# A change to a kernel

A Trainium2 kernel in raw Bass. Each change is traced through the code before it is run; then its result is given, and at the end why.

## The inputs

From the reference program:

~~~python
D_MODEL = 1024
BATCH = 1
SEQ = 256
DEPTH = 2
A_HEADS = 8
A_HEAD_DIM = 64
A_ROT_DIM = A_HEAD_DIM // 4
A_WIDTH = A_HEADS * A_HEAD_DIM
MOBA_BLOCK = 256
MOBA_TOPK = 3
MOBA_Q_CHUNK = 16
B_HEADS = 8
B_NOPE_DIM = 64
B_ROPE_DIM = 32
B_QK_DIM = B_NOPE_DIM + B_ROPE_DIM
B_V_DIM = 64
B_WIDTH = B_HEADS * B_V_DIM
B_Q_RANK = 384
B_KV_RANK = 256
ATTN_Q_BLOCK = 128
ROPE_THETA = 500000.0
N_BRANCH = 2
EPS = 1e-6
NEG = -1e30
D_FF = 2816
N_EXPERTS = 8
EXPERT_TOPK = 2
N_DENSE = (DEPTH + 1) // 2
N_MOE = DEPTH // 2
IN_SPLITS = (A_WIDTH, A_WIDTH, A_WIDTH, B_Q_RANK, B_KV_RANK, B_ROPE_DIM, N_BRANCH * D_MODEL)
IN_WIDTH = sum(IN_SPLITS)
SPLIT_IDX = tuple(int(v) for v in np.cumsum(IN_SPLITS)[:-1])
kernel_name = "hybrid_moba_mla_gated_moe_block"
_drawn_inputs = setup_inputs
def setup_inputs(seed: int = 0) -> dict:
    key = jax.random.key(seed)
    ks = jax.random.split(key, 24)
    f32 = jnp.float32
    def w(k, shape, fan_in):
        return jax.random.normal(k, shape, f32) * (fan_in ** -0.5)
    def g(k, shape):
        return 1.0 + 0.1 * jax.random.normal(k, shape, f32)
    return {
        "x": jax.random.normal(ks[0], (BATCH, SEQ, D_MODEL), f32),
        "attn_norm": g(ks[1], (DEPTH, D_MODEL)),
        "w_in": w(ks[2], (DEPTH, D_MODEL, IN_WIDTH), D_MODEL),
        "moba_q_norm": g(ks[3], (DEPTH, A_HEAD_DIM)),
        "moba_k_norm": g(ks[4], (DEPTH, A_HEAD_DIM)),
        "mla_cq_norm": g(ks[5], (DEPTH, B_Q_RANK)),
        "w_uq": w(ks[6], (DEPTH, B_Q_RANK, B_HEADS * B_QK_DIM), B_Q_RANK),
        "mla_ckv_norm": g(ks[7], (DEPTH, B_KV_RANK)),
        "w_ukv": w(ks[8], (DEPTH, B_KV_RANK, B_HEADS * (B_NOPE_DIM + B_V_DIM)), B_KV_RANK),
        "mla_q_norm": g(ks[9], (DEPTH, B_QK_DIM)),
        "mla_k_norm": g(ks[10], (DEPTH, B_QK_DIM)),
        "w_branch_a": w(ks[11], (DEPTH, A_WIDTH, D_MODEL), A_WIDTH),
        "w_branch_b": w(ks[12], (DEPTH, B_WIDTH, D_MODEL), B_WIDTH),
        "w_out": w(ks[13], (DEPTH, D_MODEL, D_MODEL), D_MODEL),
        "ffn_norm": g(ks[14], (DEPTH, D_MODEL)),
        "dense_w_gate_up": w(ks[15], (N_DENSE, D_MODEL, 2 * D_FF), D_MODEL),
        "dense_w_down": w(ks[16], (N_DENSE, D_FF, D_MODEL), D_FF),
        "router_w": w(ks[17], (N_MOE, D_MODEL, N_EXPERTS), D_MODEL),
        "expert_w_gate_up": w(ks[18], (N_MOE, N_EXPERTS, D_MODEL, 2 * D_FF), D_MODEL),
        "expert_w_down": w(ks[19], (N_MOE, N_EXPERTS, D_FF, D_MODEL), D_FF),
    }
def setup_inputs(seed=0):
    import zlib
    import numpy as np
    out = dict(_drawn_inputs(seed))
    spreads = {}
    factors = {}
    for name, (base, spread) in spreads.items():
        noise = np.random.default_rng([zlib.crc32(name.encode()), seed]).standard_normal(out[name].shape)
        drawn = base * np.exp(spread * noise) if base else spread * noise
        out[name] = __import__('jax').numpy.asarray(drawn.astype(out[name].dtype))
    for name, factor in factors.items():
        out[name] = (out[name] * factor).astype(out[name].dtype)
    return out
~~~

## The kernel

This version passes the check below. Parts that the changes do not touch are left out, as marked.

~~~python
import math
from contextlib import ExitStack
import numpy as np
import concourse.bass as bass
from concourse import mybir
F32 = mybir.dt.float32
F32R = mybir.dt.float32r
I32 = mybir.dt.int32
ALU = mybir.AluOpType
ACT = mybir.ActivationFunctionType
AX_X = mybir.AxisListType.X
P = 128
D = 1024
T = 256
NT = T // P
DT = D // P
DEPTH = 2
# ... lines 18 to 21 left out
A_DIM, A_ROT = 64, 16
B_NOPE, B_ROT, B_V = 64, 32, 64
B_DIM = B_NOPE + B_ROT
WIDTH = HEADS * A_DIM
Q_RANK, KV_RANK = 384, 256
LOW = Q_RANK + KV_RANK + B_ROT
OFF_Q, OFF_K, OFF_V, OFF_LOW = 0, WIDTH, 2 * WIDTH, 3 * WIDTH
# ... lines 29 to 34 left out
CAP = 128
PASSES = -(-T // CAP)
ITEMS = NEXP * PASSES
SLOTS = 4
# ... lines 39 to 68 left out
class Tile:
    def __init__(self, bank, fill, free, done):
        self.bank, self.fill, self.free, self.done = bank, fill, free, done
    def at(self, i, fills, drains):
        return Tile(self.bank, i * fills + self.fill, i * drains + self.free, i * drains + self.done)
class Banks:
    def __init__(self, n):
        self.fills, self.drains, self.turn = [0] * n, [0] * n, 0
    def use(self, bank, evacs=1, fills=1):
        t = Tile(bank, self.fills[bank] + 1, self.drains[bank], self.drains[bank] + evacs)
        self.fills[bank] += fills
        self.drains[bank] += evacs
        return t
# ... lines 82 to 84 left out
class Slots:
# ... lines 86 to 88 left out
    def use(self, slot, dmas, tile_key=None):
        before = self.last[slot]
        self.loads[slot] += 16 * dmas
        if tile_key is None:
            self.frees[slot] += 1
            self.last[slot] = self.frees[slot]
        else:
            self.last[slot] = tile_key
        return slot, before, self.loads[slot]
def trunk(nc, a, out):
    banks, slots = Banks(8), Slots(SLOTS)
    MIX = ["low", "q", "k", "v", "up", "g0", "g1", "g2", "g3", "bra", "brb", "wo0", "wo1"]
# ... lines 101 to 108 left out
    def plan_mixer(l):
# ... lines 110 to 114 left out
            tile["cq", l, t] = banks.turns()
            tile["ckv", l, t] = banks.turns()
        for name in "qkv":
            for t in range(NT):
                tile[name, l, t] = banks.turns()
        for j, evacs in enumerate((2, 1, 2)):
            tile["lowT", l, j] = banks.turns(8, evacs)
        for t in range(NT):
            for half in range(2):
                tile["uq", l, t, half] = banks.turns()
        for t in range(NT):
            for half in range(2):
                tile["ukv", l, t, half] = banks.turns(8, 2)
        for hp in range(4):
            tile["aT", l, hp] = banks.turns()
        banks.turn = 3
        tile["s", l, 0] = banks.turns(4)
        for k in range(16):
            if k + 1 < 16:
                tile["s", l, k + 1] = banks.turns(4)
            tile["pT", l, k] = banks.turns(4)
            if k % 2 == 0:
                tile["gate", l, k // 2] = banks.use(4 + k // 2 % 2)
            if k in (6, 7):
                for h in range(4 * (k - 6), 4 * (k - 6) + 4):
                    tile["bT", l, h] = banks.turns(4)
            if k % 4 == 0:
                tile["y", l, k // 4] = banks.use(6 + k // 4 % 2)
            if k == 10:
                for j in range(2):
                    tile["yT", l, 0, j] = banks.turns(4)
        for j in range(2):
            tile["yT", l, 1, j] = banks.turns(4)
        for m in range(DT):
            tile["br", l, m] = banks.turns(6)
        for t in range(NT):
            for half in range(2):
                tile["wo", l, t, half] = banks.turns(8)
# ... lines 153 to 160 left out
    DENSE_GU = [banks.use(t, 1, 0) for t in range(NT)]
    DENSE_TURN = banks.use(2)
    for _ in range(NGROUP - 1):
        for t in range(NT):
            banks.use(t, 1, 0)
        banks.use(2)
    for t in range(NT):
        for half in range(2):
            tile["dense", t, half] = banks.use(4 + 2 * t + half, 1, 0)
    plan_mixer(1)
    tile["route"] = banks.use(0)
    tile["rank"] = banks.use(1, 1)
    EXP_SLOTS = [(1, 2, 3, 0)[j % 4] for j in range(NGROUP)]
    exp_before, exp_loads = list(slots.last), list(slots.loads)
# ... lines 175 to 181 stand in the diff
    for j in range(NGROUP):
        exp_tile["gu", j] = banks.use(j % 2, 1, 0)
# ... lines 184 to 190 stand in the diff
    EXP_DRAINS = [x - y for x, y in zip(banks.drains, base_drains)]
    UNITS = 6 * NGROUP
    UNIT = 1024
    def gu_at(j):
        return 0 if isinstance(j, int) and j == 0 else j * 6 - 2
    def dn_at(j):
        return UNITS - 2 if isinstance(j, int) and j == NGROUP - 1 else j * 6 + 8
# ... lines 198 to 203 stand in the diff
    def item_tile(i, *key):
        t = exp_tile[key]
        return t.at(i, EXP_FILLS[t.bank], EXP_DRAINS[t.bank])
    with ExitStack() as ctx:
        def sb(name, shape, dt=F32):
            return ctx.enter_context(nc.sbuf_tensor(name, shape, dt))
        def sem(name):
            return ctx.enter_context(nc.semaphore(name))
        ps = [ctx.enter_context(nc.psum_tensor(f"ps{b}", [P, 512], F32)) for b in range(8)]
        ring = [sb(f"ring{s}", [P, SLOT]) for s in range(SLOTS)]
        x = sb("x_res", [P, NT, D])
        h = sb("h_scaled", [P, NT, D])
        MIX_COLS = 20224
# ... lines 217 to 221 left out
        gcol_rows = sb("gcol_rows", [2 * (2 * DT + 5), P])
        gcol = sb("gcol", [P, 2 * (2 * DT + 5)])
        g_heads = sb("g_heads", [P, DEPTH, 2 * A_DIM + 2 * B_DIM])
# ... lines 225 to 227 left out
        mix_at, mix = placed("mix", [P, MIX_COLS])
# ... lines 229 to 244 left out
        low = mix[:, o_low:o_low + NT * LOW].rearrange("p (t c) -> p t c", t=NT)
        lowT = mix[:, o_low + NT * LOW:o_low + NT * LOW + 5 * T].rearrange("p (r c) -> p r c", r=5)
        y = mix[:, o_low:o_low + 2 * NT * WIDTH].rearrange("p (b t c) -> p b t c", b=2, t=NT)
        o_gate = part(2 * DT * T)
        gate = mix[:, o_gate:o_gate + 2 * DT * T].rearrange("p (m c) -> p m c", m=2 * DT)
        sq = [mix[:, o_gate + w * NT * HEADS * B_DIM:o_gate + (w + 1) * NT * HEADS * B_DIM] for w in range(2)]
        o_qka = part(2 * NT * WIDTH)
        qk_a = mix[:, o_qka:o_qka + 2 * NT * WIDTH].rearrange("p (w t c) -> p w t c", w=2, t=NT)
        yT = mix[:, o_qka:o_qka + 8 * T].rearrange("p (m c) -> p m c", m=8)
        o_v = part(2 * NT * WIDTH)
        v = mix[:, o_v:o_v + 2 * NT * WIDTH].rearrange("p (b t c) -> p b t c", b=2, t=NT)
        o_qkb = part(2 * NT * HEADS * B_DIM)
        qk_b = mix[:, o_qkb:o_qkb + 2 * NT * HEADS * B_DIM].rearrange("p (w t c) -> p w t c", w=2, t=NT)
        o_ta = part(4 * 4 * P)
        qkT_a = mix[:, o_ta:o_ta + 4 * 4 * P].rearrange("p (g c) -> p g c", g=4)
        o_tb = part(HEADS * 4 * P)
        qkT_b = mix[:, o_tb:o_tb + HEADS * 4 * P].rearrange("p (g c) -> p g c", g=HEADS)
        merged = mix[:, o_tb:o_tb + DT * T].rearrange("p (m c) -> p m c", m=DT)
        prod = mix[:, o_tb + DT * T:o_tb + DT * T + 4 * T].rearrange("p (b c) -> p b c", b=2)
# ... lines 264 to 267 left out
        pT = mix[:, o_low + 2 * NT * WIDTH:o_low + 2 * NT * WIDTH + 2 * 3 * P].rearrange("p (b c) -> p b c", b=2)
# ... lines 269 to 271 left out
        sg = mix[:, o:o + NT * GROUP].rearrange("p (t c) -> p t c", t=NT)
        o = part(NT * GROUP)
        hff = mix[:, o:o + NT * GROUP].rearrange("p (t c) -> p t c", t=NT)
        o = part(NT * CAP)
        sel = mix[:, o:o + NT * CAP].rearrange("p (t c) -> p t c", t=NT)
        o = part(4 * (ITEMS + 2))
        route = mix[:, o:o + 4 * (ITEMS + 2)].rearrange("p (q i) -> p q i", q=4)
        o = part(8)
        stage, stage_g = mix[:, o:o + 4], mix[:, o + 4:o + 8]
        o = part(16 * 8)
        r16 = [mix[:, o + 16 * j:o + 16 * j + 16].rearrange("p (t e) -> p t e", t=NT) for j in range(8)]
        o = part(2 * 128)
        r128 = [mix[:, o + 128 * j:o + 128 * j + 128].rearrange("p (t e j) -> p t e j", t=NT, e=NEXP) for j in range(2)]
        o = part(16)
        r2 = [mix[:, o + 2 * j:o + 2 * j + 2] for j in range(8)]
        at = [mix_at + 4 * top[0]]
        def sr(name, shape):
            t_ = nc.alloc_sbuf_tensor_at(name, shape, F32R, offset=at[0])
            at[0] += 4 * math.prod(shape[1:])
# ... lines 291 to 296 stand in the diff
        n_items = nc.alloc_sbuf_tensor_at("n_items", [1, 1], I32, offset=at[0])
        at[0] += 4
        assert at[0] <= mix_at + 4 * MIX_COLS, (at[0], mix_at + 4 * MIX_COLS)
        ye = [nc.alloc_sbuf_tensor_at(f"ye_{p_}", [CAP, D], F32R, offset=hT_at + 4 * D * n)
# ... lines 301 to 304 left out
        drained = [sem(f"bank{b}_drained") for b in range(8)]
        x_in = sem("x_in")
        const_in = sem("const_in")
        gain_in = sem("gain_in")
# ... lines 309 to 335 left out
        unit_used = sem("unit_used")
        turned_hi = sem("turned_hi")
        gathered_hi = sem("gathered_hi")
# ... lines 339 to 344 stand in the diff
        route_ready = sem("route_ready")
        items_known = sem("items_known")
        moe_zeroed = sem("moe_zeroed")
# ... lines 348 to 351 left out
        def view(b, *shape):
            n = math.prod(shape)
            flat = ps[b][:, 0:n]
            return flat if len(shape) == 1 else flat.rearrange("p (a c) -> p a c", a=shape[0])
        def w_view(slot, kts, cols, at=0):
# ... lines 357 to 367 stand in the diff
            def rows(ap):
                return ap.rearrange("(k p) c -> p k c", p=P)
            def until_free(slot, before):
                if isinstance(before, int):
                    sp.wait_ge(freed[slot], before)
                elif before == "dense":
                    sp.wait_ge(split_ready, UNITS)
                elif before is not None:
                    sp.wait_ge(filled[tile[before].bank], tile[before].fill)
            def load_mixer(l, names):
                w_in = a["w_in"][l]
                for name in names:
                    slot, before, _ = chunk[l, name]
                    until_free(slot, before)
                    if name == "up":
                        n = 3 * HEADS * B_DIM
                        parts = [(w_view(slot, 3, HEADS * B_DIM), rows(a["w_uq"][l])),
                                 (w_view(slot, 2, D, n), rows(a["w_ukv"][l]))]
                    elif name[:2] == "br":
                        w = a["w_branch_a"] if name == "bra" else a["w_branch_b"]
                        parts = [(w_view(slot, 4, D), rows(w[l]))]
                    elif name[:2] == "wo":
                        j = int(name[2])
                        parts = [(w_view(slot, 4, D), rows(a["w_out"][l, j * WIDTH:(j + 1) * WIDTH, :]))]
                    else:
                        at, n = {"low": (OFF_LOW, LOW), "q": (OFF_Q, WIDTH), "k": (OFF_K, WIDTH),
                                 "v": (OFF_V, WIDTH)}.get(name) or (OFF_GATE + WIDTH * int(name[1]), WIDTH)
                        parts = [(w_view(slot, DT, n), rows(w_in[:, at:at + n]))]
                    for dst, src in parts:
                        sp.dma_start(dst, src).then_inc(loaded[slot], 16)
            def load_gate_up(slot, gate_up, j):
                dst = ring[slot][:, 0:2 * GU].rearrange("p (k s c) -> p k s c", k=DT, s=2)
                for n in range(2):
                    sp.dma_start(dst[:, :, n, :], rows(gate_up[:, bass.ds(j * GROUP + n * DFF, GROUP)])).then_inc(
                        loaded[slot], 16)
            def load_down(slot, down, j):
# ... lines 404 to 410 stand in the diff
            load_gate_up(even, gu, 0)
            load_down(even, dn, 0)
            until_free(odd, dense_before[1])
            load_gate_up(odd, gu, 1)
            def split(n):
                sp.wait_ge(split_ready, n)
# ... lines 417 to 419 left out
            with sp.Fori(0, (NGROUP - 3) // 2) as i:
# ... lines 421 to 427 left out
            load_mixer(1, MIX)
            def load_experts(k):
                with sp.Fori(0 if k else 1, NEXP) as e:
                    load_expert(e, e + k * NEXP)
            def load_expert(e, item):
                gu, dn = a["expert_w_gate_up"][0, e], a["expert_w_down"][0, e]
                for j, slot in enumerate(EXP_SLOTS):
# ... lines 435 to 442 left out
                    else:
                        sp.wait_ge(split_ready, base + (gu_at(g) + 4))
                    load_gate_up(slot, gu, j)
                    if not fresh:
                        sp.wait_ge(split_ready, base + (dn_at(g) + 2))
# ... lines 448 to 450 left out
            sp.wait_ge(items_known, 1)
            n = sp.value_load(n_items[0:1, 0:1], min_val=NEXP, max_val=ITEMS)
            with sp.If(n > NEXP):
                for k in range(1, PASSES):
                    load_experts(k)
            last = item_tile(n, "scatter", 3)
            sp.wait_ge(drained[last.bank], last.done)
            sp.dma_start(out[0].rearrange("(t p) c -> p t c", p=P), x[:, :, :]).then_inc(out_done, 16)
            sp.wait_ge(out_done, 16)
        @block.tensor
        def _(pe):
            def fill(t):
                pe.wait_ge(drained[t.bank], t.free)
# ... lines 464 to 466 left out
            def evacuated(t):
                pe.wait_ge(drained[t.bank], t.done)
# ... lines 469 to 667 left out
            def split_unit(n, at):
                pe.wait_ge(split_ready, n + (at + 1))
# ... lines 670 to 744 left out
            def gather(n_sel, tiles, sel_tile):
                pe.wait_ge(sel_ready, n_sel)
                for g, t_ in enumerate(tiles):
                    fill(t_)
                    for j in range(4):
                        for t in range(NT):
                            last = pe.matmul(ps[t_.bank][:, j * CAP:(j + 1) * CAP],
# ... lines 752 to 758 left out
            def scatter(i):
                pe.wait_ge(ye_hi, i * 2 + 2)
                for t_ in prev_y(i):
                    evacuated(t_)
                evacuated(prev_selT(i - 1))
                for t in range(NT):
                    for half in range(2):
                        t_ = item_tile(i, "scatter", 2 * t + half)
                        fill(t_)
                        for n, part_ in enumerate(ye):
                            last = pe.matmul(ps[t_.bank][:, :], selT[:, t * P:(t + 1) * P],
                                             part_[:, half * 512:(half + 1) * 512], start=n == 0, stop=n == 1)
                        last.then_inc(filled[t_.bank], 1)
            def expert(i):
                n = (i + 1) * UNITS
# ... lines 774 to 790 stand in the diff
            mixer(0)
            dense()
            mixer(1)
            routing()
            pe.wait_ge(moe_zeroed, 1)
            for t_ in tile["y0"]:
# ... lines 797 to 805 stand in the diff
            n = pe.value_load(n_items[0:1, 0:1], min_val=NEXP, max_val=ITEMS)
            with pe.If(n > NEXP):
                with pe.Fori(NEXP, ITEMS) as i:
                    expert(i)
            scatter(n)
        @block.scalar
        def _(act):
# ... lines 813 to 827 stand in the diff
            def norm(n, l, gain_name, parts=False):
                for t in range(NT):
                    act.activation(h[:, t, :], x[:, t, :], ACT.Square, accum_out=ss_x[:, t:t + 1]).then_inc(norm_sq, 1)
                for dp in range(DT // 2) if parts else range(1, DT // 2, 2):
                    t_ = tile["hT", n, dp]
                    full(t_)
                    if parts:
                        for j in range(2):
                            act.mul(hT_parts[0][:, 2 * dp + j, :], view(t_.bank, 2, T)[:, j, :],
                                    gain(l, gain_name, 2 * dp + j)).then_inc(gathered_hi, 1)
                        continue
                    for j in range(2):
                        act.mul(hT[:, 2 * dp + j, :], view(t_.bank, 2, T)[:, j, :],
                                gain(l, gain_name, 2 * dp + j)).then_inc(drained[t_.bank], 1)
            def mixer(l):
                norm(2 * l, l, "attn")
                for t in range(NT):
                    for name, j, n, at in (("cq", 0, Q_RANK, 0), ("ckv", 1, KV_RANK, Q_RANK)):
                        t_ = tile[name, l, t]
                        full(t_)
                        c = 2 * t + j
                        act.activation(mix[:, o_gate + c * Q_RANK:o_gate + c * Q_RANK + n], ps[t_.bank][:, 0:n], ACT.Square,
                                       accum_out=ss_low[:, c:c + 1]).then_inc(low_sq, 1)
                        m = n if name == "cq" else LOW - Q_RANK
                        copy_out(low[:, t, at:at + m], t_, ps[t_.bank][:, 0:m])
                act.wait_ge(low_sq, 4 * (l + 1))
                for w, name in enumerate("qk"):
                    for t in range(NT):
                        t_ = tile[name, l, t]
                        full(t_)
# ... lines 858 to 861 left out
                for t in range(NT):
                    t_ = tile["v", l, t]
                    full(t_)
                    copy_out(v[:, 0, t, :], t_, ps[t_.bank][:, :])
                for j, rs in enumerate(((0, 1), (2,), (3, 4))):
                    t_ = tile["lowT", l, j]
                    full(t_)
                    for n, r in enumerate(rs):
                        g = gain(l, "cq", r) if r < 3 else gain(l, "ckv", r - 3)
                        act.mul(lowT[:, r, :], ps[t_.bank][:, n * T:(n + 1) * T], g).then_inc(drained[t_.bank], 1)
                act.wait_ge(sq_used, 4 * l + 1)
                n = HEADS * B_DIM // 2
                for t in range(NT):
                    for half in range(2):
                        t_ = tile["uq", l, t, half]
                        full(t_)
                        at = (2 * t + half) * n
                        last = act.activation(sq[0][:, at:at + n], ps[t_.bank][:, 0:n], ACT.Square)
# ... lines 880 to 892 left out
                for t in range(NT):
                    for half in range(2):
                        t_ = tile["ukv", l, t, half]
                        act.wait_ge(drained[t_.bank], t_.done)
# ... lines 897 to 935 left out
                for g in range(8):
                    t_ = tile["gate", l, g]
                    act.wait_ge(drained[t_.bank], t_.done)
# ... lines 939 to 942 left out
                for t in range(NT):
                    for half in range(2):
                        t_ = tile["wo", l, t, half]
                        act.wait_ge(drained[t_.bank], t_.done)
                norm(2 * l + 1, l, "ffn", l == 0)
# ... lines 948 to 953 left out
            def turned_y(l, b):
                for j in range(2):
                    t_ = tile["yT", l, b, j]
                    full(t_)
                    copy_out(yT[:, 4 * b + 2 * j:4 * b + 2 * j + 2, :], t_, view(t_.bank, 2, T))
            def copy_high(q, slot, before, load):
# ... lines 960 to 963 left out
                act.copy(w_hi[q][:, :], ring[slot][:, q * UNIT:(q + 1) * UNIT]).then_inc(hi_ready, 1)
# ... lines 965 to 968 left out
            def turned_high(t_, tiles):
                full(t_)
                act.copy(hffT[0][:, :, 0:tiles * P], view(t_.bank, 2, T)[:, :, 0:tiles * P]).then_inc(turned_hi, 1)
            def dense():
                def up(j, s, q, turn):
                    before = None if isinstance(j, int) and j == 0 else gu_at(j - 1) + q
                    load = (loaded[DENSE_SLOTS[s]], turn * 32 + (dense_loads[s] + 32))
                    copy_high(q, DENSE_SLOTS[s], before, load if q == 0 else None)
# ... lines 977 to 980 left out
                def step(j, s, turn, first=False, last=False):
                    if not first:
                        down(j - 1, 1 - s, turn)
                    if not last:
                        for q in range(3):
                            up(j + 1, 1 - s, q, turn + 1 if not first else 0)
                    silu([t_.at(j, 1, 1) for t_ in DENSE_GU], gu_at(j) + 4)
                    if not last:
                        up(j + 1, 1 - s, 3, turn)
                    turned_high(DENSE_TURN.at(j, 1, 1), NT)
                for q in range(4):
                    up(0, 0, q, 0)
# ... lines 993 to 996 left out
                step(NGROUP - 2, 1, (NGROUP - 3) // 2)
                step(NGROUP - 1, 0, (NGROUP - 3) // 2, last=True)
                down(NGROUP - 1, 0, NGROUP // 2)
# ... lines 1000 to 1006 stand in the diff
            for t in range(NT):
                for half in range(2):
# ... lines 1009 to 1024 stand in the diff
                    act.copy(ye[0][:, half * 512:(half + 1) * 512], ps[t_.bank][:, :]).then_inc(ye_hi, 1)
            def take_rows(i):
                for n in range(4):
                    full(item_tile(i, "scatter", n))
                t_ = prev_selT(i)
                full(t_)
                copy_out(selT[:, :], t_, ps[t_.bank][:, 0:T])
            def expert(i):
                n = (i + 1) * UNITS
                def up(j, q):
                    slot = EXP_SLOTS[j]
                    before = i * UNITS + (gu_at(NGROUP - 1) + q) if j == 0 else n + (gu_at(j - 1) + q)
                    use = EXP_SLOTS[:j + 1].count(slot)
                    load = (loaded[slot], i * (32 * EXP_USES[slot]) + (exp_loads[slot] + 32 * use))
                    copy_high(q, slot, before, load if q == 0 else None)
                def down(j):
                    slot = EXP_SLOTS[j]
                    for q in (4, 5):
                        before = i * UNITS + (UNITS - 6 + q) if j == 0 else n + (dn_at(j - 1) + q - 4)
# ... lines 1044 to 1050 stand in the diff
                    if j:
                        down(j - 1)
                    if j < NGROUP - 1:
                        for q in range(3):
                            up(j + 1, q)
# ... lines 1056 to 1066 stand in the diff
            n = act.value_load(n_items[0:1, 0:1], min_val=NEXP, max_val=ITEMS)
            with act.If(n > NEXP):
                with act.Fori(NEXP, ITEMS) as i:
                    expert(i)
            results(n)
        @block.vector
        def _(dve):
# ... lines 1074 to 1078 left out
            def full(t_):
                dve.wait_ge(filled[t_.bank], t_.fill)
            def norm(n, l, gain_name, parts=False):
                dve.wait_ge(norm_rstd, n + 1)
                for t in range(NT):
                    dve.tensor_scalar(h[:, t, :], x[:, t, :], rs_x[:, t:t + 1], None, ALU.mult).then_inc(h_scaled, 1)
                if parts:
                    for dp in range(DT // 2):
                        t_ = tile["hT", n, dp]
                        dve.wait_ge(gathered_hi, 2 * dp + 2)
                        for j in range(2):
                            m = 2 * dp + j
                            dve.scalar_tensor_tensor(
                                out=hT_parts[1][:, m, :], in0=view(t_.bank, 2, T)[:, j, :], scalar=gain(l, gain_name, m),
                                in1=hT_parts[0][:, m, :].bitcast(F32), op0=ALU.mult, op1=ALU.subtract).then_inc(
                                drained[t_.bank], 1)
                    return
                for dp in range(0, DT // 2, 2):
                    t_ = tile["hT", n, dp]
                    full(t_)
                    for j in range(2):
                        dve.tensor_scalar(hT[:, 2 * dp + j, :], view(t_.bank, 2, T)[:, j, :],
                                          gain(l, gain_name, 2 * dp + j), None, ALU.mult).then_inc(drained[t_.bank], 1)
            def head_pieces(l, w):
                branch_b = w >= 2
                buf = (qk_b if branch_b else qk_a)[:, w % 2, :, :]
                dim, rot = (B_DIM, B_ROT) if branch_b else (A_DIM, A_ROT)
# ... lines 1106 to 1108 left out
                g0 = (0, A_DIM, 2 * A_DIM, 2 * A_DIM + B_DIM)[w]
                g = g_heads[:, l, g0:g0 + dim].unsqueeze(1).broadcast_to([P, NT * HEADS, dim])
# ... lines 1111 to 1118 left out
                def scale():
                    dve.wait_ge(head_rstd, 4 * l + w + 1)
                    step(dve.tensor_tensor(heads, heads, rs, ALU.mult))
# ... lines 1122 to 1128 left out
                def total():
                    step(dve.tensor_tensor(x12, x12, tmp, ALU.add))
                    dve.sem_inc(qk_normed, 1)
                return [scale, gains, cross, straight, total]
            def mixer(l):
                norm(2 * l, l, "attn")
                dve.wait_ge(low_rstd, l + 1)
                for t in range(NT):
                    for j, (lo, hi) in enumerate(((0, Q_RANK), (Q_RANK, Q_RANK + KV_RANK))):
                        t_ = tile[("cq", "ckv")[j], l, t]
                        dve.wait_ge(drained[t_.bank], t_.done)
                        dve.tensor_scalar(low[:, t, lo:hi], low[:, t, lo:hi], rs_low[:, 2 * t + j:2 * t + j + 1], None,
                                          ALU.mult).then_inc(low_scaled, 1)
# ... lines 1142 to 1146 left out
                for w in range(2):
                    sum_squares(w)
                    for t in range(NT):
                        t_ = tile["qk"[w], l, t]
                        dve.wait_ge(drained[t_.bank], t_.done)
# ... lines 1152 to 1155 left out
                for t in range(NT):
                    for half in range(2):
                        t_ = tile["uq", l, t, half]
                        dve.wait_ge(drained[t_.bank], t_.done)
                def softmax_max(k):
# ... lines 1161 to 1167 left out
                    ins.then_inc(drained[t_.bank], 1)
                    dve.wait_ge(drained[t_.bank], t_.done)
                    dve.reduce_max(row_max[:, k % 2, 0:1], sc[:, k % 2, 0:P], AX_X)
                    step(dve.reduce_max(row_max[:, k % 2, 1:2], sc[:, k % 2, P:3 * P], AX_X))
                    dve.tensor_scalar(neg_max[:, k % 2, :], row_max[:, k % 2, :], -1.0, None, ALU.mult).then_inc(max_ready, 1)
                def take_y(quad):
# ... lines 1174 to 1179 left out
                    dve.tensor_tensor(y[:, b, :, q * T:(q + 1) * T].rearrange("p t (h c) -> p t h c", c=A_DIM),
                                      ps[t_.bank][:, :].rearrange("p (t h c) -> p t h c", t=NT, c=A_DIM),
                                      inv.unsqueeze(3).broadcast_to([P, NT, 4, A_DIM]), ALU.mult).then_inc(drained[t_.bank], 1)
# ... lines 1183 to 1190 left out
                for m in range(DT):
# ... lines 1192 to 1196 left out
                    ins = dve.tensor_tensor(pair, view(t_.bank, 2, T), gates, ALU.mult)
                    ins.then_inc(drained[t_.bank], 1)
                    dve.wait_ge(drained[t_.bank], t_.done)
                    dve.tensor_tensor(merged[:, m, :], pair[:, 0, :], pair[:, 1, :], ALU.add).then_inc(merged_ready, 1)
                add_to_x("wo", l)
                norm(2 * l + 1, l, "ffn", l == 0)
            def add_to_x(*key):
                for t in range(NT):
                    for half in range(2):
                        t_ = tile[(*key, t, half)]
                        if key[0] != "dense":
                            full(t_)
                        xs = x[:, t, half * 512:(half + 1) * 512]
                        dve.tensor_tensor(xs, xs, ps[t_.bank][:, :], ALU.add).then_inc(drained[t_.bank], 1)
            def split_low(q, slot, n, at):
                dve.wait_ge(hi_ready, n + (at + 1))
                dve.tensor_tensor(w_lo[q][:, :], ring[slot][:, q * UNIT:(q + 1) * UNIT], w_hi[q][:, :].bitcast(F32),
                                  ALU.subtract).then_inc(split_ready, 1)
            def hidden(tiles, n_silu):
                for t, t_ in enumerate(tiles):
                    dve.wait_ge(silu_done, n_silu + t)
                    dve.tensor_tensor(hff[:, t, :], sg[:, t, :], ps[t_.bank][:, GROUP:2 * GROUP], ALU.mult).then_inc(
                        drained[t_.bank], 1)
            def turned_low(t_, n_turned, tiles):
                dve.wait_ge(turned_hi, n_turned)
                cols = slice(0, tiles * P)
                dve.tensor_tensor(hffT[1][:, :, cols], view(t_.bank, 2, T)[:, :, cols], hffT[0][:, :, cols].bitcast(F32),
                                  ALU.subtract).then_inc(drained[t_.bank], 1)
            def dense():
                def up(j, s, q):
                    split_low(q, DENSE_SLOTS[s], 0, gu_at(j) + q)
# ... lines 1228 to 1230 left out
                def step(j, s, first=False):
                    if not first:
                        down(j - 1, 1 - s)
                    if not (isinstance(j, int) and j == NGROUP - 1):
                        for q in range(3):
                            up(j + 1, 1 - s, q)
                    hidden([t_.at(j, 1, 1) for t_ in DENSE_GU], j * NT + 1)
                    if not (isinstance(j, int) and j == NGROUP - 1):
                        up(j + 1, 1 - s, 3)
                    turned_low(DENSE_TURN.at(j, 1, 1), j + 1, NT)
                dve.memset(zero[:, :].bitcast(F32), 0.0).then_inc(zero_set, 1)
                for q in range(4):
                    up(0, 0, q)
                step(0, 0, True)
                with dve.Fori(0, (NGROUP - 3) // 2) as i:
                    step(i * 2 + 1, 1)
                    step(i * 2 + 2, 0)
                step(NGROUP - 2, 1)
                step(NGROUP - 1, 0)
# ... lines 1250 to 1256 stand in the diff
            mixer(0)
            dense()
            dve.wait_ge(unit_used, UNITS)
            add_to_x("dense")
            mixer(1)
            t_ = tile["route"]
            full(t_)
# ... lines 1264 to 1270 left out
            dve.tensor_copy(lg, view(t_.bank, NT, NEXP)).then_inc(drained[t_.bank], 1)
            dve.wait_ge(drained[t_.bank], t_.done)
# ... lines 1273 to 1277 left out
            step(dve.tensor_tensor(r128[1], r128[1], lower, ALU.mult))
# ... lines 1279 to 1282 left out
            dve.tensor_tensor(less, lg, r2[0].unsqueeze(2).broadcast_to([P, NT, NEXP]), ALU.subtract).then_inc(route_ready, 1)
            dve.wait_ge(sel_bits, 1)
            dve.wait_ge(route_exp, 1)
            step(dve.tensor_tensor(ex, ex, chosen, ALU.mult))
            step(dve.reduce_sum(r2[1], ex, AX_X))
            step(dve.reciprocal(r2[2], r2[1]))
            step(dve.tensor_tensor(ex, ex, r2[2].unsqueeze(2).broadcast_to([P, NT, NEXP]), ALU.mult))
            t_ = tile["rank"]
            full(t_)
            pos = ps[t_.bank][:, 0:16].rearrange("p (t e) -> p t e", t=NT)
            dve.scalar_tensor_tensor(out=tmp16, in0=pos, scalar=1.0, in1=chosen, op0=ALU.add, op1=ALU.mult)
            step(dve.reduce_max(r2[3][:, 0:1], ps[t_.bank][:, 16:24], AX_X))
            step(dve.tensor_scalar(r2[4][:, 0:1], r2[3][:, 0:1], float(CAP), float(ITEMS - NEXP), ALU.is_gt, ALU.mult))
            step(dve.tensor_scalar(r2[5][:, 0:1], r2[4][:, 0:1], float(NEXP), None, ALU.add))
            dve.tensor_copy(n_items[0:1, 0:1], r2[5][0:1, 0:1]).then_inc(items_known, 1)
            for k in range(PASSES):
                lo = 1 + k * NEXP
                dve.tensor_scalar(route[:, 0:2, lo:lo + NEXP], tmp16, -1.0 - k * CAP, None, ALU.add)
                last = dve.tensor_copy(route[:, 2:4, lo:lo + NEXP], ex)
            step(last)
            dve.sem_inc(drained[t_.bank], 1)
# ... lines 1304 to 1307 left out
            def one_hot(column, n_staged):
                stage_item(stage, column, n_staged)
                for t in range(NT):
                    last = dve.tensor_scalar(sel[:, t, :], slot_no, stage[:, t:t + 1], None, ALU.is_equal)
# ... lines 1312 to 1326 stand in the diff
                    cols = slice(half * 512, (half + 1) * 512)
                    dve.tensor_tensor(ye[1][:, cols], ps[t_.bank][:, :], ye[0][:, cols].bitcast(F32),
                                      ALU.subtract).then_inc(drained[t_.bank], 1)
            def add_scatter(i):
                stage_item(stage_g, i, i * 2 + 2)
                for n in range(4):
                    t_ = item_tile(i, "scatter", n)
                    full(t_)
                    t, half = n // 2, n % 2
                    xs = x[:, t, half * 512:(half + 1) * 512]
                    dve.scalar_tensor_tensor(out=xs, in0=ps[t_.bank][:, :], scalar=stage_g[:, 2 + t:3 + t], in1=xs,
                                             op0=ALU.mult, op1=ALU.add).then_inc(drained[t_.bank], 1)
            def expert(i):
                n = (i + 1) * UNITS
                silus = i * NGROUP + (NT * NGROUP + 1)
                def up(j, q):
                    split_low(q, EXP_SLOTS[j], n, gu_at(j) + q)
# ... lines 1344 to 1350 stand in the diff
                    if j:
                        down(j - 1)
                    if j < NGROUP - 1:
                        for q in range(3):
                            up(j + 1, q)
# ... lines 1356 to 1368 stand in the diff
            with dve.If(n > NEXP):
                with dve.Fori(NEXP, ITEMS) as i:
                    expert(i)
            results(n)
            add_scatter(n)
        @block.gpsimd
        def _(pool):
            pool.memset(half_neg[:, :], -0.5).then_inc(half_set, 1)
            pool.wait_ge(half_set, 1)
            def rstd(dst, src, parts, ms_sem, n, done):
                for lo, hi, width in parts:
                    last = pool.tensor_scalar(dst[:, lo:hi], src[:, lo:hi], 1.0 / width, EPS, ALU.mult, ALU.add)
# ... lines 1381 to 1384 left out
            def norm(n):
                pool.wait_ge(norm_sq, 2 * n + 2)
                rstd(rs_x, ss_x, [(0, 2, D)], norm_ms, n + 1, norm_rstd)
            for l in range(DEPTH):
# ... lines 1389 to 1392 left out
                for w in range(4):
                    if w == 2:
                        for t in range(NT):
                            t_ = tile["ckv", l, t]
                            pool.wait_ge(drained[t_.bank], t_.done)
                        for t in range(NT):
                            dst = qk_b[:, 1, t, :].rearrange("p (h c) -> p h c", c=B_DIM)[:, :, B_NOPE:]
# ... lines 1400 to 1403 left out
                    rstd(rs_h[:, w, :], ss_h[:, w, :], [(0, 16, B_DIM if w >= 2 else A_DIM)], head_ms, 4 * l + w + 1,
                         head_rstd)
                norm(2 * l + 1)
_INS = ["x", "attn_norm", "w_in", "moba_q_norm", "moba_k_norm", "mla_cq_norm", "w_uq", "mla_ckv_norm", "w_ukv",
        "mla_q_norm", "mla_k_norm", "w_branch_a", "w_branch_b", "w_out", "ffn_norm", "dense_w_gate_up",
        "dense_w_down", "router_w", "expert_w_gate_up", "expert_w_down"]
def build(nc, shapes):
    args = {n: nc.dram_tensor(f"in_{n}_dram", s, F32, kind="ExternalInput").ap() for n, s in shapes.items()}
    out = nc.dram_tensor("out_dram", (1, T, D), F32, kind="ExternalOutput").ap()
# ... lines 1413 to 1422 left out
~~~

## The check

Each version is built for the chip and then run in the instruction-level simulator with its race detector on. The run must end, and the outputs must be finite and agree with the reference within bounds. A version can fail by a data race, a semaphore race, a deadlock, NaN or inf, wrong values, a read of memory that it has not written, or a refusal by the build. The simulator fills memory that was never written with NaN and refuses most reads of bytes that still belong to an earlier tile. The race detector takes semaphore waits and drains, with what follows from them, as order. Queue order serves between TensorE's matmuls and transposes, except in the row-tile case below; on another engine it does not order a compute instruction's write after an earlier compute instruction's read, whatever the distance. It also counts as data races, when nothing orders them, two engines on one PSUM bank and 32-partition quadrant, reads included; two matmuls from different row tiles of one tiling mode into one bank and quadrant; and two Pool instructions in which different Q7 cores both read or both write the same 16 partitions, the cores being counted from each operand's start partition. A wait on an engine's compute instruction covers its earlier compute instructions. Most reads of SBUF or PSUM bytes last written under another tensor's name are refused, padding included.

## Change 1, to the kernel above

~~~diff
--- before.py
+++ after.py
@@ -175,7 +175,7 @@
     EXP_USES = [EXP_SLOTS.count(s) for s in range(SLOTS)]
     DENSE_DOWNS = [16 * len(range(DENSE_SLOTS.index(s), NGROUP, 2)) if s in DENSE_SLOTS else 0 for s in range(SLOTS)]
     exp_tile = {}
-    tile["gather0"] = [banks.use(6, 4), banks.use(7, 4)]
+    tile["gather0"] = [banks.use(6), banks.use(7)]
     tile["selT0"] = banks.use(3)
     tile["y0"] = [banks.use(4, 1, 0), banks.use(5, 1, 0)]
     base_fills, base_drains = list(banks.fills), list(banks.drains)
@@ -184,7 +184,7 @@
         exp_tile["turn", j] = banks.use(2)
     for n in range(4):
         exp_tile["scatter", n] = banks.use(6 + n % 2)
-    exp_tile["gather", 0], exp_tile["gather", 1] = banks.use(6, 4), banks.use(7, 4)
+    exp_tile["gather", 0], exp_tile["gather", 1] = banks.use(6), banks.use(7)
     exp_tile["selT",] = banks.use(3)
     exp_tile["y", 0], exp_tile["y", 1] = banks.use(4, 1, 0), banks.use(5, 1, 0)
     EXP_FILLS = [x - y for x, y in zip(banks.fills, base_fills)]
@@ -198,6 +198,8 @@
     def prev_y(i):
         return [Tile(t_.bank, i * EXP_FILLS[t_.bank] + t_.fill, i * EXP_DRAINS[t_.bank] + t_.free,
                      i * EXP_DRAINS[t_.bank] + t_.done) for t_ in tile["y0"]]
+    def own_gather(i):
+        return [t_.at(i, EXP_FILLS[t_.bank], EXP_DRAINS[t_.bank]) for t_ in tile["gather0"]]
     def prev_selT(i):
         t_ = tile["selT0"]
         return t_.at(i, EXP_FILLS[t_.bank], EXP_DRAINS[t_.bank])
@@ -291,6 +293,8 @@
             return t_
         hT_parts = [sr(f"hT_{p_}", [P, DT, T]) for p_ in ("hi", "lo")]
         w_hi, w_lo = ([sr(f"w_{p_}{q}", [P, UNIT]) for q in range(6)] for p_ in ("hi", "lo"))
+        g_row_at = (at[0] - mix_at) // 4 - D
+        g_row = mix[:, g_row_at:g_row_at + D]
         hffT = [sr(f"hffT_{p_}", [P, GROUP // P, T]) for p_ in ("hi", "lo")]
         selT = sr("selT", [CAP, T])
         zero = sr("zero", [P, P])
@@ -339,6 +343,8 @@
         ye_hi = sem("ye_hi")
         scattered = sem("scattered")
         zero_set = sem("zero_set")
+        g_row_in = sem("g_row_in")
+        h_gained = sem("h_gained")
         route_in = sem("route_in")
         route_exp = sem("route_exp")
         sel_bits = sem("sel_bits")
@@ -357,11 +363,12 @@
             return ring[slot][:, at:at + kts * cols].rearrange("p (k c) -> p k c", k=kts)
         GU = DT * GROUP
         G0 = {"attn": 0, "ffn": DT, "cq": 2 * DT, "ckv": 2 * DT + 3}
+        GN = {"attn": DT, "ffn": DT, "cq": 3, "ckv": 2}
         GL = 2 * DT + 5
         def gain(l, name, j):
-            c = l * GL + G0[name] + j
+            c = DEPTH * G0[name] + l * GN[name] + j
             return gcol[:, c:c + 1]
-        GAIN_ROW_DMAS = 4 * DEPTH
+        GAIN_ROW_DMAS = 4
         block = ctx.enter_context(nc.Block())
         @block.sync
         def _(sp):
@@ -404,7 +411,11 @@
                 sp.dma_start(w_view(slot, GROUP // P, D, 2 * GU), rows(down[bass.ds(j * GROUP, GROUP), :])).then_inc(
                     loaded_down[slot], 16)
             sp.dma_start(x[:, :, :], a["x"][0].rearrange("(t p) c -> p t c", p=P)).then_inc(x_in, 16)
-            load_mixer(0, MIX)
+            load_mixer(0, MIX[:1])
+            sp.wait_ge(gain_in, 16 * GAIN_ROW_DMAS)
+            sp.wait_ge(const_in, 16)
+            sp.wait_ge(route_in, 16 * 5)
+            load_mixer(0, MIX[1:])
             gu, dn = a["dense_w_gate_up"][0], a["dense_w_down"][0]
             even, odd = DENSE_SLOTS
             until_free(even, dense_before[0])
@@ -774,17 +785,18 @@
                 outs = [item_tile(i, "y", half) for half in range(2)]
                 hidden = lambda j: [item_tile(i, "gu", j)]
                 turned = lambda j: item_tile(i, "turn", j)
+                for t_ in own_gather(i):
+                    evacuated(t_)
                 gate_up(n, 0, hidden(0))
-                scatter(i)
                 turn_hidden(hidden(0), turned(0), 1)
                 for j in range(1, NGROUP):
                     gate_up(n, gu_at(j), hidden(j))
+                    if j == 1:
+                        scatter(i)
                     down(n, dn_at(j - 1), turned(j - 1), outs, j == 1, False)
                     turn_hidden(hidden(j), turned(j), 1)
                 gather(i + 2, [item_tile(i, "gather", g) for g in range(2)], item_tile(i, "selT"))
                 down(n, dn_at(NGROUP - 1), turned(NGROUP - 1), outs, False, True)
-                for g in range(2):
-                    evacuated(item_tile(i, "gather", g))
             pe.wait_ge(const_in, 16)
             pe.wait_ge(gain_in, 16 * GAIN_ROW_DMAS)
             pe.transpose(ps[7][:, 0:2 * GL], gcol_rows[:, :], ident[0:2 * GL, 0:2 * GL]).then_inc(gcol_set, 1)
@@ -797,9 +809,8 @@
                 fill(t_)
                 pe.matmul(ps[t_.bank][:, :], zero[:, :], zero[:, :].unsqueeze(1).broadcast_to([P, 4, P]),
                           start=True, stop=True)
+            pe.wait_ge(h_gained, NT)
             gather(1, tile["gather0"], tile["selT0"])
-            for g in range(2):
-                evacuated(tile["gather0"][g])
             with pe.Fori(0, NEXP) as i:
                 expert(i)
             pe.wait_ge(items_known, 1)
@@ -813,15 +824,14 @@
             def full(t_):
                 act.wait_ge(filled[t_.bank], t_.fill)
             act.dma_start(cst[:, :], a["consts"]).then_inc(const_in, 16)
-            for l in range(DEPTH):
-                for name, w, n in (("attn", "attn_norm", DT), ("ffn", "ffn_norm", DT), ("cq", "mla_cq_norm", 3),
-                                   ("ckv", "mla_ckv_norm", 2)):
-                    r = l * GL + G0[name]
-                    act.dma_start(gcol_rows[r:r + n, :], a[w][l].rearrange("(r c) -> r c", c=P)).then_inc(gain_in, 16)
-                at = 0
-                for w, n in (("moba_q_norm", A_DIM), ("moba_k_norm", A_DIM), ("mla_q_norm", B_DIM), ("mla_k_norm", B_DIM)):
-                    act.dma_start(g_heads[:, l, at:at + n], a[w][l].partition_broadcast(P)).then_inc(route_in, 16)
-                    at += n
+            for name, w, n in (("attn", "attn_norm", DT), ("ffn", "ffn_norm", DT), ("cq", "mla_cq_norm", 3),
+                               ("ckv", "mla_ckv_norm", 2)):
+                r = DEPTH * G0[name]
+                act.dma_start(gcol_rows[r:r + DEPTH * n, :], a[w].rearrange("l (r c) -> (l r) c", c=P)).then_inc(gain_in, 16)
+            at = 0
+            for w, n in (("moba_q_norm", A_DIM), ("moba_k_norm", A_DIM), ("mla_q_norm", B_DIM), ("mla_k_norm", B_DIM)):
+                act.dma_start(g_heads[:, :, at:at + n], a[w].partition_broadcast(P)).then_inc(route_in, 16)
+                at += n
             act.dma_start(router[:, :, :], a["router_w"][0].rearrange("(k p) e -> p k e", p=P)).then_inc(route_in, 16)
             def copy_out(dst, t_, src):
                 act.copy(dst, src).then_inc(drained[t_.bank], 1)
@@ -1000,7 +1010,7 @@
             act.wait_ge(x_in, 16)
             act.wait_ge(gain_in, 16 * GAIN_ROW_DMAS)
             act.wait_ge(const_in, 16)
-            act.wait_ge(route_in, 16 * 9)
+            act.wait_ge(route_in, 16 * 5)
             act.wait_ge(gcol_set, 2)
             mixer(0)
             dense()
@@ -1009,16 +1019,13 @@
                     t_ = tile["dense", t, half]
                     act.wait_ge(drained[t_.bank], t_.done)
             mixer(1)
+            act.dma_start(g_row, a["ffn_norm"][DEPTH - 1].partition_broadcast(P)).then_inc(g_row_in, 16)
             act.wait_ge(route_ready, 1)
             act.activation(r16[4], r16[1], ACT.Exp).then_inc(route_exp, 1)
             def gathered(tiles):
                 for g, t_ in enumerate(tiles):
                     full(t_)
-                    for j in range(4):
-                        m = 4 * g + j
-                        act.mul(hT_parts[0][:, m, 0:CAP], ps[t_.bank][:, j * CAP:(j + 1) * CAP],
-                                gain(1, "ffn", m)).then_inc(gathered_hi, 1)
-            gathered(tile["gather0"])
+                    act.copy(hT_parts[0][:, 4 * g:4 * g + 4, 0:CAP], view(t_.bank, 4, CAP)).then_inc(gathered_hi, 1)
             def results(i):
                 act.wait_ge(unit_used, (i + 1) * UNITS)
                 for half, t_ in enumerate(prev_y(i)):
@@ -1044,7 +1051,9 @@
                         use = EXP_SLOTS[:j + 1].count(slot)
                         load = (loaded_down[slot], i * (16 * EXP_USES[slot]) + (DENSE_DOWNS[slot] + 16 * use))
                         copy_high(q, slot, before, load if q == 4 else None)
-                for q in range(4):
+                up(0, 0)
+                gathered(own_gather(i))
+                for q in range(1, 4):
                     up(0, q)
                 results(i)
                 for j in range(NGROUP):
@@ -1056,11 +1065,10 @@
                     silu([item_tile(i, "gu", j)], n + (gu_at(j) + 4))
                     if j < NGROUP - 1:
                         up(j + 1, 3)
-                    if j == 0:
+                    if j == 1:
                         take_rows(i)
                     turned_high(item_tile(i, "turn", j), 1)
                 down(NGROUP - 1)
-                gathered([item_tile(i, "gather", g) for g in range(2)])
             with act.Fori(0, NEXP) as i:
                 expert(i)
             act.wait_ge(items_known, 1)
@@ -1250,7 +1258,7 @@
                 down(NGROUP - 1, 0)
             dve.wait_ge(x_in, 16)
             dve.wait_ge(const_in, 16)
-            dve.wait_ge(route_in, 16 * 9)
+            dve.wait_ge(route_in, 16 * 5)
             dve.wait_ge(gcol_set, 1)
             dve.tensor_copy(gcol[:, :], ps[7][:, 0:2 * GL]).then_inc(gcol_set, 1)
             dve.wait_ge(gcol_set, 2)
@@ -1312,15 +1320,14 @@
                 last.then_inc(sel_ready, 1)
             def gathered(tiles, n_hi):
                 for g, t_ in enumerate(tiles):
-                    dve.wait_ge(gathered_hi, n_hi + 4 * g)
-                    for j in range(4):
-                        m = 4 * g + j
-                        dve.scalar_tensor_tensor(
-                            out=hT_parts[1][:, m, 0:CAP], in0=ps[t_.bank][:, j * CAP:(j + 1) * CAP],
-                            scalar=gain(1, "ffn", m), in1=hT_parts[0][:, m, 0:CAP].bitcast(F32), op0=ALU.mult,
-                            op1=ALU.subtract).then_inc(drained[t_.bank], 1)
+                    dve.wait_ge(gathered_hi, n_hi + g)
+                    cols = slice(4 * g, 4 * g + 4)
+                    dve.tensor_tensor(hT_parts[1][:, cols, 0:CAP], view(t_.bank, 4, CAP),
+                                      hT_parts[0][:, cols, 0:CAP].bitcast(F32), ALU.subtract).then_inc(drained[t_.bank], 1)
             one_hot(1, 1)
-            gathered(tile["gather0"], DT + 4)
+            dve.wait_ge(g_row_in, 16)
+            for t in range(NT):
+                dve.tensor_tensor(h[:, t, :], h[:, t, :], g_row, ALU.mult).then_inc(h_gained, 1)
             def results(i):
                 for half, t_ in enumerate(prev_y(i)):
                     dve.wait_ge(ye_hi, i * 2 + (half + 1))
@@ -1344,7 +1351,9 @@
                 def down(j):
                     for q in (4, 5):
                         split_low(q, EXP_SLOTS[j], n, dn_at(j) + q - 4)
-                for q in range(4):
+                up(0, 0)
+                gathered(own_gather(i), i * 2 + (DT + 1))
+                for q in range(1, 4):
                     up(0, q)
                 results(i)
                 for j in range(NGROUP):
@@ -1356,13 +1365,12 @@
                     hidden([item_tile(i, "gu", j)], silus + j)
                     if j < NGROUP - 1:
                         up(j + 1, 3)
-                    if j == 0:
+                    if j == 1:
                         add_scatter(i)
                     turned_low(item_tile(i, "turn", j), i * NGROUP + (NGROUP + 1 + j), 1)
                     if j == NGROUP // 2:
                         one_hot(i + 2, i * 2 + 3)
                 down(NGROUP - 1)
-                gathered([item_tile(i, "gather", g) for g in range(2)], i * DT + (2 * DT + 4))
             with dve.Fori(0, NEXP) as i:
                 expert(i)
             n = dve.value_load(n_items[0:1, 0:1], min_val=NEXP, max_val=ITEMS)
~~~

### Trace

1. Hunks in order.
- `gather0` and `exp_tile["gather", g]` on banks 6 and 7 plan one drain instead of four.
- `own_gather(i)` is new.
- `g_row` is a view of `mix` just below `hffT`.
- Semaphores `g_row_in` and `h_gained` are new.
- The `gcol` index layout changes, and `GAIN_ROW_DMAS` becomes 4.
- SP loads `MIX[:1]`, waits on the constants, then loads the rest.
- PE `expert`: waits on `own_gather` first, runs `scatter(i)` after `gate_up` of j=1, and loses its trailing waits.
- PE prologue: waits on `h_gained`, and drops its waits on `gather0`.
- ACT: merged gain DMAs, `route_in` 5, `g_row` DMA, one-copy `gathered`, called after `up(0, 0)`; `take_rows` at j=1; prologue and trailing `gathered` removed.
- DVE: the same moves, one subtract per bank, and `h` multiplied by `g_row`.

2. Gain layout. The row starts are 0, 16, 32 and 38, and the total is 42 = `2 * GL`. For l=1, ckv, j=1, c = 2·19 + 2 + 1 = 41, the last column. Each DMA writes rows l·n+r, matching `l * GN[name] + j`. `g_heads[:, :, at:at+n]` is [128, 2, n], against a broadcast [2, n] source. Four DMAs give `gain_in` 64; four head DMAs plus the router give `route_in` 80. SP, ACT and DVE wait for those totals, and ACT issues the DMAs before any wait of its own. These counts agree.

3. Does `g_row` land on live bytes? From `o_low` the mixer parts add up as 2816+4096+2048+2048+3072+2048+4096 = 20224 = `MIX_COLS`, which suggests `o_tb` is 16128. `g_row` has `w_lo[5]`'s 1024 columns, near 17120, so it lies in `merged` and possibly slightly in `prod`; the exact base is left out. ACT's mixer waits for every `wo` tile's `t_.done` before the DMA, so the PE reads of `merged` and DVE's earlier `prod` reads are over. The DMA writes and DVE reads both use the name `mix`, and `dve.wait_ge(g_row_in, 16)` stands between. DVE later writes `w_lo[5]` over its own reads. Queue order is not relied on: `h_gained`, PE gather, `filled`, ACT copy and `gathered_hi` return to DVE first. The overlay is ordered.

4. In-place `h`. PE's transposes read `h` before the route matmul, and DVE waited for `route` to be full before this multiply. PE waits for `h_gained` at `NT` = 2 before the first gather. Only gathers read `h` afterwards, so the gain is applied once per row. The selected value is the same as before, since the gain now multiplies ahead of a one-hot selection.

5. New gather operands. `view(t_.bank, 4, CAP)` is [128, 4, 128], all 512 columns; the destination slice has the same shape. DVE has one PSUM input and one SBUF input. `gathered_hi` holds 8 after the layer-0 ffn norm. Item 0 waits for 9 and 10; item 1 for 11 and 12; ACT supplies two per item. DVE reads each bank only after ACT's copy. The PE wait on `own_gather(i)` covers both parts before `gate_up`.

6. Can the move of `scatter(i)` to j=1 block? PE finishes `gate_up` for j=1, so ACT's `up(2, 0..3)` can see their `unit_used`. ACT then reaches `take_rows`; DVE passes `hidden` and `up(2, 3)` and reaches `add_scatter`. Scatter tiles 2 and 3 wait for drains of tiles 0 and 1, which DVE can give. Inside a normal item this order does not cycle.

7. Are the drain counts right through the items? Let B be `base_drains[6]`, recorded after `gather0`'s planned drain. `EXP_DRAINS[6]` is scatter 0, scatter 2 and gather: 3. Scatter 0 of item i therefore has `free` = B + 3i.
- Before item 0's `gathered`, the actual count is B−1, because the prologue `gathered` is gone. Its call inside item 0 gives B; `scatter(0)` passes and adds 2, giving B+2.
- Item 1: `own_gather(1).done` = B+3; `gathered` brings B+3; scatter 0 needs B+3 and passes; the item ends at B+5.
- Item 7: starts at B+20, reaches B+21, ends at B+23.
Loop items are consistent, with the gather of the last executed item still undrained.

8. What follows the loops? With `n` = 8, PE runs `scatter(n)`. Its first tile is `item_tile(n, "scatter", 0)` on bank 6, and `fill(t_)` does `pe.wait_ge(drained[t.bank], t.free)` with `free` = B+24. The actual value is B+23. Who could supply the missing drain? Expert 7 on PE did `gather(9, ...)` into banks 6 and 7, but its consumers would be `gathered(own_gather(8))`, called only inside `expert(8)`. After the loops ACT has only `results(n)`. DVE has `results(n)` and `add_scatter(n)`. DVE's `results` handles `prev_y`, whose banks are 4 and 5. `add_scatter(n)` must first pass `full(item_tile(n, "scatter", 0))`, a fill PE has not made.

9. Does the other branch escape? With `n` = 16 = `ITEMS`, the count ends at B−1+48 = B+47 against `free` = B+48. It is the same shortage of one, also on bank 7. The old trailing `gathered([item_tile(i, "gather", g) ...])` had drained this last gather within item n−1; the move removed that. Nothing else in the printed code increments `drained[6]` at that stage. PE waits on DVE's drain, DVE waits on PE's scatter, and SP waits for `last.done` before the output DMA.

10. Weighing. Overlay, gain layout, `gathered_hi` counts and item-internal order close on printed waits. The shortage of one drain on bank 6 at `scatter(n)` is independent of timing and of routing. The forecast is a hang after the last item, before the output is stored.

Verdict before the run: it deadlocks (chance of passing: 4 in 100).

### Result

The version deadlocked.

~~~text
DeadlockException: Deadlock detected!
simulate(): machine quiescent with 11 timeline(s) still parked — deadlock:
  Core 0: DVE waits for PE, PE waits for DVE.
  The program has branches, so an instruction said to be still to come may never run.
  Core 0: DVE is stuck at I-7534 (TensorScalarPtr, kernel.py:1344): bank6_filled (Sem114) is 38 and must be >= 39. PE I-4292 (Matmult, kernel.py:780) would add 1, but comes 1 instruction after I-4291, where PE is stuck; 1 more instruction would add to it.
  Core 0: PE is stuck at I-4291 (Matmult, kernel.py:780): bank6_drained (Sem122) is 42 and must be >= 43. DVE I-7534 (TensorScalarPtr, kernel.py:1344) would add 1, but DVE is stuck at it; 1 more instruction would add to it.
  Core 0: PL is stuck at I-7631 (EventSemaphore, just after kernel.py:1392): barrier_Pool_Activation_PE_DVE_SP_gather (Sem96) is 1 and must be >= 4. SP I-7628 (Drain, just after kernel.py:469) would add 1, but comes 2 instructions after I-767, where SP is stuck; 2 more instructions would add to it.
  Core 0: SP is stuck at I-767 (DMACopy, kernel.py:469): bank7_drained (Sem123) 
~~~

## Trying a fix

Step 8 found it. PE, stuck at `bank6_drained` 42 of 43, is at its B+23 against B+24, and DVE's `bank6_filled` 38 of 39 is the unmade scatter. The SP line is cut. ACT and DVE must take `own_gather(n)` after both branches, draining banks 6 and 7.

~~~diff
--- before.py
+++ after.py
@@ -1077,4 +1077,5 @@
                 with act.Fori(NEXP, ITEMS) as i:
                     expert(i)
+            gathered(own_gather(n))
             results(n)
         @block.vector
@@ -1378,4 +1379,5 @@
                 with dve.Fori(NEXP, ITEMS) as i:
                     expert(i)
+            gathered(own_gather(n), n * 2 + (DT + 1))
             results(n)
             add_scatter(n)
~~~

Expert n-1 already fills both gather tiles before its last `down`, so ACT can copy them. `gathered_hi` stands at 2n+8 and rises to 2n+9 and 2n+10, which DVE waits for. Each bank then gains its missing drain, and `scatter(n)` passes at 43. The `filled` wait orders the copies after the last gate-up reads. The items ran to the tail in the failing run. Values compared only at the end, and register expressions in `n`, remain the risk. Chance of passing: 88 in 100.

The patched version passed the check.

The run confirms that the tail calls close the hang and that the outputs agree; the patched version was not run on a chip. The patch cures the fault: both banks are really read before `scatter(n)` refills them. It keeps every move of the change. The copies and subtracts that it adds for item n feed no later matmul; they serve only to drain the two banks, as the trailing call in the last item did before the change. The branch with `n` = 16 stays unproven.

## Why change 1 failed

A tile's `free` counts every drain planned before it on its bank, so each of those drains needs an instruction that makes it before the tile can be filled. That rule comes from `Banks.use` and `fill(t_)`. Before the change, the prologue `gathered` and the trailing call in `expert` drained each gather before the next scatter, the last one included. A chip would hang too (not run), since the debugging page of the Trainium skill names unsatisfiable semaphore waits as a cause of hangs.

The trace in hindsight. The forecast was right, and by the true cause. Steps 7 and 8 decided it. The result settles that n was 8, so step 9's branch, with n = 16, stays not run, though its B+47 against B+48 recounts correctly.

Step 2 is false in "SP, ACT and DVE wait for those totals": DVE waits for `route_in` 80 but has no printed wait on `gain_in`; it takes the gains behind `gcol_set`, after PE's wait on `gain_in`.

Step 3's "near 17120" rests on left-out lines; the patched version, which keeps that overlay, reports no fault there in the simulator.

To carry over. When a consumer moves from the end of a loop body to the start of the next one, count the semaphore after the last trip: the final producer needs a drain before any wait that plans on it.
